# A change to a kernel

A Trainium2 kernel in raw Bass for eight cores. Each change is traced through the code before it is run; then its result is given, and at the end why.

## The inputs

From the reference program:

~~~python
D_MODEL = 1024
BATCH = 1
SEQ = 1024
DEPTH = 1
PLE_DIM = 256
EPS = 1e-6
RG_WIDTH = 512
RG_BLOCKS = 8
RG_BLOCK_DIM = RG_WIDTH // RG_BLOCKS
RG_CONV = 4
RG_C = 8.0
FOX_HEADS = 8
FOX_HEAD_DIM = 64
FOX_WIDTH = FOX_HEADS * FOX_HEAD_DIM
FOX_QBLOCK = 128
FOX_F_BIAS = 3.0
ML_HEADS = 4
ML_HEAD_DIM = 128
ML_WIDTH = ML_HEADS * ML_HEAD_DIM
ML_CHUNK = 128
ML_F_BIAS = 3.0
MIX_WIDTH = RG_WIDTH + FOX_WIDTH + ML_WIDTH
IN_SIZES = (RG_WIDTH, RG_WIDTH,
            FOX_WIDTH, FOX_WIDTH, FOX_WIDTH, FOX_HEADS, FOX_WIDTH,
            ML_WIDTH, ML_WIDTH, ML_WIDTH, ML_HEADS, ML_HEADS, ML_WIDTH, ML_WIDTH)
IN_WIDTH = sum(IN_SIZES)
kernel_name = "hybrid_rglru_fox_mlstm_parallel_heads"
_drawn_inputs = setup_inputs
def setup_inputs(seed: int = 0) -> dict:
    key = jax.random.key(seed)
    ks = jax.random.split(key, 20)
    def nrm(k, shape, scale):
        return scale * jax.random.normal(k, shape, jnp.float32)
    u = jax.random.uniform(ks[10], (DEPTH, RG_WIDTH), jnp.float32, minval=0.9, maxval=0.999)
    a0 = u ** (1.0 / RG_C)
    rg_lambda = jnp.log(a0) - jnp.log1p(-a0)
    return {
        "x": nrm(ks[0], (BATCH, SEQ, D_MODEL), 1.0),
        "p": nrm(ks[1], (DEPTH, BATCH, SEQ, PLE_DIM), 1.0),
        "norm_g": 1.0 + nrm(ks[2], (DEPTH, D_MODEL), 0.02),
        "w_in": nrm(ks[3], (DEPTH, D_MODEL, IN_WIDTH), D_MODEL ** -0.5),
        "rg_conv_w": nrm(ks[4], (DEPTH, RG_CONV, RG_WIDTH), RG_CONV ** -0.5),
        "rg_conv_b": nrm(ks[5], (DEPTH, RG_WIDTH), 0.01),
        "rg_wa": nrm(ks[6], (DEPTH, RG_BLOCKS, RG_BLOCK_DIM, RG_BLOCK_DIM), RG_BLOCK_DIM ** -0.5),
        "rg_ba": nrm(ks[7], (DEPTH, RG_WIDTH), 0.01),
        "rg_wx": nrm(ks[8], (DEPTH, RG_BLOCKS, RG_BLOCK_DIM, RG_BLOCK_DIM), RG_BLOCK_DIM ** -0.5),
        "rg_bx": nrm(ks[9], (DEPTH, RG_WIDTH), 0.01),
        "rg_lambda": rg_lambda,
        "fox_b_f": FOX_F_BIAS + nrm(ks[11], (DEPTH, FOX_HEADS), 0.5),
        "fox_q_g": 1.0 + nrm(ks[12], (DEPTH, FOX_HEAD_DIM), 0.02),
        "fox_k_g": 1.0 + nrm(ks[13], (DEPTH, FOX_HEAD_DIM), 0.02),
        "ml_b_i": nrm(ks[14], (DEPTH, ML_HEADS), 0.5),
        "ml_b_f": ML_F_BIAS + nrm(ks[15], (DEPTH, ML_HEADS), 0.5),
        "w_out": nrm(ks[16], (DEPTH, MIX_WIDTH, D_MODEL), (MIX_WIDTH ** -0.5) * ((2 * DEPTH) ** -0.5)),
        "ple_norm_g": 1.0 + nrm(ks[17], (DEPTH, D_MODEL), 0.02),
        "w_ple_gate": nrm(ks[18], (DEPTH, D_MODEL, D_MODEL), D_MODEL ** -0.5),
        "w_ple": nrm(ks[19], (DEPTH, PLE_DIM, D_MODEL), 0.5 * PLE_DIM ** -0.5),
    }
def setup_inputs(seed=0):
    import zlib
    import numpy as np
    out = dict(_drawn_inputs(seed))
    spreads = {}
    factors = {'rg_conv_b': 4.632,
     'rg_ba': 64.0,
     'rg_bx': 64.0,
     'fox_b_f': 25.064,
     'fox_q_g': 8.0,
     'fox_k_g': 8.0,
     'ml_b_f': 21.477,
     'ple_norm_g': 64.0}
    for name, (base, spread) in spreads.items():
        noise = np.random.default_rng([zlib.crc32(name.encode()), seed]).standard_normal(out[name].shape)
        drawn = base * np.exp(spread * noise) if base else spread * noise
        out[name] = __import__('jax').numpy.asarray(drawn.astype(out[name].dtype))
    for name, factor in factors.items():
        out[name] = (out[name] * factor).astype(out[name].dtype)
    return out
~~~

## The kernel

This version passes the check below. Parts that the changes do not touch are left out, as marked.

~~~python
from contextlib import ExitStack
import concourse.bass as bass
from concourse import mybir
ALU = mybir.AluOpType
ACT = mybir.ActivationFunctionType
AX_X = mybir.AxisListType.X
F32 = mybir.dt.float32
FR = mybir.dt.float32r
CORES = 8
P = 128
S = 1024
D = 1024
KD = D // P
HALF = 512
NB = S // P
OWN = NB - 1
OWN0 = OWN * P
PLE = 256
KP = PLE // P
EPS = 1e-6
KB = 1024
BIG = 1e30
RG_T = 4
RG_C = 8.0
FOX_H, FOX_D = 8, 64
FOX_R = FOX_D + 1
ML_H = 4
CH = 128
CV = CH + 2
NG = 16
ALL_GROUPS = ("fox_v", "rg_x", "ml_a", "ml_b", "fox_k")
OWN_GROUPS = ("ml_q", "fox_q", "ml_o", "ml_gate", "rg_gate", "fox_gate")
RING, OWN_RING = 10, 4
N_MAIN = KD * len(ALL_GROUPS)
TAIL = [("in", 4, k) for k in range(4, KD)] + [("in", 5, k) for k in range(KD)]
TAIL += [("w_out", r, h) for r in (8, 9, 10, 11, 0, 1, 2, 3, 4, 5) for h in range(2)]
TAIL += [("w_out", r, h) for h in range(2) for r in (6, 7)]
N_TAIL = len(TAIL)
H_ORDER = [i // 2 + KD // 2 * (i % 2) for i in range(KD)]
GATE = [(r, h) for r in H_ORDER[:4] for h in range(2)] + [(r, h) for h in range(2) for r in H_ORDER[4:]]
EARLY, N_LATE = 3, 11
LATE = [("w_gate", r, h) for r, h in GATE[:N_LATE]]
LOW_POOL = (3, 5, 7, 9)
LOW_DVE = tuple(n for n in range(N_LATE) if n not in LOW_POOL)
TAIL += [("w_gate", r, h) for r, h in GATE[N_LATE:]]
T_GATE = N_MAIN + N_TAIL
N_GATE = len(TAIL) - N_TAIL
TAIL_LAST = {3: 1, KD + 3: 2}
SPLIT_AT = {0: (2,), 1: (3,), 3: (4,), 4: (5,), 7: (6, 7), 8: (8,), **{n - 1: (n,) for n in range(10, N_TAIL)}, 9: (9, 10)}
OWN_STEPS = [("in", g, k) for g in range(4) for k in range(KD)] + [("in", 4, k) for k in range(4)]
O_RG, O_PLE = 4 * KD, len(OWN_STEPS)
OWN_STEPS += [("ple", h, k) for h in range(2) for k in range(KP)]
BESIDE = [("own", O_RG + j) for j in range(4)] + [("tail", n) for n in range(N_TAIL)]
N_BESIDE = len(BESIDE) - 4
OWN_LAST = {KD * g + KD - 1: g + 1 for g in range(4)}
OWN_AT = {
    1: {1: 0, 3: 1, 5: 2, 7: 3, 11: 4, 14: 5, 17: 6, 20: 7},
    2: {7 + 3 * i: 8 + i for i in range(KD)},
    3: {},
    4: {**{1 + 3 * i: 16 + i for i in range(KD)}, **{31 + 2 * i: 24 + i for i in range(KD)}},
}
SCORES_AT = (7, 10, 12, 15, 17, 20, 22, 25)
PT_AT = (*SCORES_AT[1:], 28)
AV_AT = (*(i + 1 for i in SCORES_AT[1:]), 30)
EARLY_AT = {9: 0, 14: 1, 19: 2}
LATE_AT = {31: (3,), 32: (4,), 33: (5,), 35: (6,)}
C_NG, C_PG, C_CW, C_CB, C_BA, C_BX, C_LAM, C_QG, C_KG, C_TINY, C_EPS, C_VP = 0, 8, 16, 32, 36, 40, 44, 48, 49, 50, 51, 52
N_PRM = 60
G_BIAS, G_VALID, G_PAD, G_KEEP = 0, 16, 24, 32
N_GC = 96
RD, RA = 12, 14
MD = 8
GD_RAW, GD_LOGS, GD_WEIGHTS, GD_MAXIMA, N_GD = 4, 8, 22, 26, 32
def bc(ap, n):
    return ap.unsqueeze(2).broadcast_to([ap.shape[0], ap.shape[1], n])
def bc1(ap, n):
    return ap.unsqueeze(1).broadcast_to([ap.shape[0], n, ap.shape[1]])
def chunks(group, first=0, end=KD):
    return range(KD * group + first, KD * group + end)
def main_freed(n):
    g, k = divmod(n, KD)
    if n >= N_MAIN:
        i = n - N_MAIN
        return ("last", TAIL_LAST[i]) if i in TAIL_LAST else ("tail", i + 1 - sum(1 for j in TAIL_LAST if j < i))
    if g == 0:
        return ("unit", KD) if k == KD - 1 else ("step", k + 1)
    if g == 1:
        return ("unit", KD + k + 1) if k % 2 else ("step", KD - 1 + k // 2 + 1)
    return ("unit", KD * (g + 1)) if k == KD - 1 else ("step", KD - 1 + RG_T + (KD - 1) * (g - 2) + k + 1)
def own_freed(j):
    if j in OWN_LAST:
        return "unit", OWN_LAST[j]
    return "step", j + 1 - sum(1 for i in OWN_LAST if i < j)
def load_order():
    order = [("main", n) for n in range(KD, RING)] + [("own", j) for j in range(OWN_RING)]
    order += [("main", n + RING) for n in range(KD)]
    for g in range(1, len(ALL_GROUPS)):
        for i in range(NB * KD):
            unit, k = divmod(i, KD)
            if g == 1 and unit % 2 and k in (3, 7):
                order.append(("main", KD + unit - 1 + k // 4 + RING))
            if g > 1 and unit == NB - 1:
                order.append(("main", KD * g + k + RING))
            if i in OWN_AT[g]:
                order.append(("own", OWN_AT[g][i] + OWN_RING))
    order += [("late", n) for n in range(EARLY)]
    for i, (kind, n) in enumerate(BESIDE):
        order.append(("main", N_MAIN + n + RING) if kind == "tail" else ("own", n + OWN_RING))
        if SCORES_AT[-1] <= i < SCORES_AT[-1] + N_LATE - EARLY:
            order.append(("late", EARLY + i - SCORES_AT[-1]))
    order += [("main", N_MAIN + n + RING) for n in range(N_TAIL, len(TAIL))]
    return [(kind, n) for kind, n in order if n < {"main": N_MAIN + len(TAIL), "own": len(OWN_STEPS), "late": N_LATE}[kind]]
def hybrid(nc, io):
    ctx = ExitStack()
    with ctx:
        BASE = 16512
        top = nc.sbuf_usable_end
        ctx.enter_context(nc.sbuf_tensor("arena", [P, (top - BASE - 96) // 4], F32))
        def at(name, shape, dt, off):
            size = 4
            for n in shape[1:]:
                size *= n
            assert BASE + off + size <= top, (name, off, size)
            return nc.alloc_sbuf_tensor_at(name, shape, dt, offset=BASE + off)
        def sem(name):
            return ctx.enter_context(nc.semaphore(name))
        xh = at("xh", [P, KD, S], FR, 0)
        xl = at("xl", [P, KD, S], FR, 32 * KB)
        o = 64 * KB
        main_h = [at(f"main_h{i}", [P, HALF], FR, o + 4 * KB * i) for i in range(RING)]
        main_l = [at(f"main_l{i}", [P, HALF], FR, o + 4 * KB * i + 2 * KB) for i in range(RING)]
        main_raw = [at(f"main_raw{i}", [P, HALF], F32, o + 4 * KB * i + 2 * KB) for i in range(RING)]
        o += 4 * KB * RING
        own_h = [at(f"own_h{i}", [P, HALF], FR, o + 4 * KB * i) for i in range(OWN_RING)]
        own_l = [at(f"own_l{i}", [P, HALF], FR, o + 4 * KB * i + 2 * KB) for i in range(OWN_RING)]
        own_raw = [at(f"own_raw{i}", [P, HALF], F32, o + 4 * KB * i + 2 * KB) for i in range(OWN_RING)]
        o += 4 * KB * OWN_RING
        RK = o
        xraw = [at(f"xraw{n}", [P, HALF], F32, RK + 2 * KB * n) for n in range(2 * KD)]
        zx = [at(f"zx{c}", [P, S], F32, RK + 4 * KB * c) for c in range(3)]
        xc = [at(f"xc{i}", [P, S], F32, RK + (12 + 4 * i) * KB) for i in range(2)]
        ra = at("ra", [P, S], F32, RK + 20 * KB)
        ri = at("ri", [P, S], F32, RK + 24 * KB)
        wad = at("wad", [P, 2, RG_T, P], F32, RK + 28 * KB)
        keys = at("keys", [FOX_R, FOX_H, S], F32, RK)
        late_at = [(28 * KB, 44 * KB), (48 * KB, 52 * KB), (56 * KB, 60 * KB)]
        late_at += [(RK + 4 * KB * i, RK + 4 * KB * i + 2 * KB) for i in range(N_LATE - EARLY)]
        late_h = [at(f"late_h{i}", [P, HALF], FR, a) for i, (a, b) in enumerate(late_at)]
        late_l = [at(f"late_l{i}", [P, HALF], FR, b) for i, (a, b) in enumerate(late_at)]
        late_raw = [at(f"late_raw{i}", [P, HALF], F32, b) for i, (a, b) in enumerate(late_at)]
        RV = RK + 32 * KB
        xn = [at(f"xn{i}", [P, D], F32, RV + 4 * KB * i) for i in range(4)]
        vals = at("vals", [P, NB, HALF], F32, RV)
        yh = [at(f"yh{i}", [P, 4, P], FR, 4 * KB * i) for i in range(3)]
        yl = [at(f"yl{i}", [P, 4, P], FR, 32 * KB + 4 * KB * i) for i in range(3)]
        x_own = [at(f"x_own{h}", [P, HALF], F32, (20 + 4 * h) * KB) for h in range(2)]
        RB = RV + 16 * KB
        wg = at("wg", [P, KD, 96], FR, RB)
        wg_raw = at("wg_raw", [P, KD, NG], F32, RB + 3 * KB)
        gx = at("gx", [96, S], F32, RB + 4224)
        dg = at("dg", [P, NB, P], F32, RB + 8 * KB + 256)
        kn = [at(f"kn{i}", [P, FOX_H, FOX_R], F32, RB + 2112 * i) for i in range(2)]
        sq = at("sq", [P, HALF], F32, RB + 4224)
        tok = at("tok", [P, HALF], F32, RB + 4224 + 2 * KB)
        tokg = at("tokg", [P, HALF], F32, RB + 4224 + 4 * KB)
        probs = at("probs", [P, S], F32, RB)
        probsT = at("probsT", [P, NB, P], F32, RB + 4 * KB)
        mg_t = at("mg_t", [P, HALF], F32, RB + 8 * KB)
        fox_o = at("fox_o", [P, HALF], F32, RB + 10 * KB)
        ht = at("ht", [P, D], F32, RB + 4 * KB)
        th = at("th", [P, D], F32, RB + 8 * KB)
        o = RB + 12 * KB + 256
        cst = at("cst", [P, 4, P], F32, o)
        ident, mask, tri, ones = [cst[:, i, :] for i in range(4)]
        zeros = cst[0:1, :, :].rearrange("p i c -> p (i c)")[:, 1:P + 1]
        prm = at("prm", [P, N_PRM], F32, o + 2 * KB)
        pre = at("pre", [P, 32], F32, o + 2 * KB + 256)
        stat = at("stat", [P, 5, NB], F32, o + 2 * KB + 384)
        rstd, eps_r, half_r, rk_scale, quarter_r = [stat[:, i, :] for i in range(5)]
        x_sums = quarter_r
        o += 2 * KB + 544
        col_c = at("col_c", [P, NB, FOX_H], F32, o)
        col_w = at("col_w", [P, ML_H, OWN], F32, o + 256)
        col_kw = at("col_kw", [P, ML_H, OWN], F32, o + 384)
        w_inter = at("w_inter", [P, ML_H], F32, o + 512)
        den_floor = at("den_floor", [P, ML_H], F32, o + 544)
        hs = at("hs", [P, 4, FOX_H], F32, o + 576)
        fox_max = at("fox_max", [P, FOX_H], F32, o + 704)
        fox_den = at("fox_den", [P, FOX_H], F32, o + 736)
        ml_den = at("ml_den", [P, ML_H], F32, o + 768)
        fin = at("fin", [P, 4], F32, o + 800)
        o += 832
        pT_raw = at("pT_raw", [P, KP, P], F32, o)
        kw = [at(f"kw{i}", [P, 2, CH], F32, o + 1 * KB * i) for i in range(2)]
        vt = [at(f"vt{i}", [P, 2, CV], F32, o + 2 * KB + 1056 * i) for i in range(2)]
        o += 2 * KB + 2112
        ml_qT = at("ml_qT", [P, ML_H, CH], F32, o)
        ml_og = at("ml_og", [P, HALF], F32, o + 2 * KB)
        hT_h = at("hT_h", [P, KD, P], FR, o)
        o += 2 * KB
        gz = at("gz", [P, NG, NB], F32, o)
        gl = at("gl", [P, 12, NB], F32, o + 512)
        gf = at("gf", [P, 12, NB], F32, o + 896)
        gi = at("gi", [P, FOX_H, NB], F32, o + 1280)
        lw = at("lw", [P, ML_H, NB], F32, o + 1536)
        sfx = at("sfx", [P, ML_H, OWN], F32, o + 1664)
        gm = at("gm", [P, 1], F32, o + 1824)
        msp = at("msp", [P, ML_H], F32, o + 1856)
        wi = at("wi", [P, ML_H], F32, o + 1888)
        df = at("df", [P, ML_H], F32, o + 1920)
        o += 2 * KB
        fox_g = at("fox_g", [P, HALF], F32, o)
        ml_c = at("ml_c", [P, 2, CV], F32, o + 2 * KB)
        own_kT = at("own_kT", [P, 2, CH], F32, o + 2 * KB + 1056)
        tsp = at("tsp", [P, ML_H, P], F32, o)
        peak = at("peak", [P, P], F32, o + 2 * KB)
        zr = at("zr", [P, P], F32, o + 2 * KB + 512)
        mxw = at("mxw", [P, 96 + 2 * ML_H], F32, o + 3 * KB)
        o += 4 * KB + 32
        ml_e = at("ml_e", [P, ML_H, CH], F32, o)
        gc = at("gc", [P, N_GC], F32, o)
        y_rg = at("y_rg", [P, RG_T, P], F32, o + 2 * KB)
        pT_h = at("pT_h", [P, KP, P], FR, o + 4 * KB)
        pT_l = at("pT_l", [P, KP, P], FR, o + 5 * KB)
        o += 6 * KB
        rstd_row = at("rstd_row", [P, S], F32, o)
        qT = at("qT", [P, FOX_H, P], F32, o)
        hT_l = at("hT_l", [P, KD, P], FR, o)
        ml_n = at("ml_n", [P, ML_H, CV], F32, o + 4 * KB)
        pS = ctx.enter_context(nc.psum_tensor("pS", [P, 2 * HALF], F32))
        pA0, pA1, pO, pT, pC, pV = [ctx.enter_context(nc.psum_tensor(n, [P, HALF], F32))
                                    for n in ("pA0", "pA1", "pO", "pT", "pC", "pV")]
        pA = [pA0, pA1]
        FOX_K_BANK = [(pA0, pA1, pV)[b % 3] for b in range(NB)]
        V_BANK = [pA0[:, :], pA1[:, :], pO[:, :], pT[:, :], pC[:, :], pV[:, :], pS[:, 0:HALF], pS[:, HALF:]]
        l_prm, l_cst, l_wad, l_gc, l_wg, l_pT, l_xo, l_out = [sem(n) for n in (
            "params_loaded", "consts_loaded", "rg_weights_loaded", "gate_consts_loaded", "gate_weights_loaded", "p_loaded",
            "own_x_loaded", "out_saved")]
        l_x = [sem(f"xT_loaded{n}") for n in range(2 * KD)]
        l_xn = [sem(f"x_loaded{i}") for i in range(4)]
        l_main = [sem(f"weights_loaded{i}") for i in range(RING)]
        l_own = [sem(f"own_weights_loaded{i}") for i in range(OWN_RING)]
        l_late = [sem(f"late_weights_loaded{i}") for i in range(N_LATE)]
        s_oh, s_osp, s_wg = sem("own_weights_hi"), sem("own_weights_split"), sem("gate_weights_split")
        s_mu, s_ms, s_ts = sem("main_unit_done"), sem("main_chunk_used"), sem("tail_chunk_used")
        s_ou, s_os, s_tu = sem("own_unit_done"), sem("own_chunk_used"), sem("tail_unit_done")
        s_rp, s_g, s_rgp = sem("rstd_spread"), sem("gate_rows_done"), sem("rg_gates_done")
        s_gt, s_gs, s_gb = sem("gate_rows_transposed"), sem("gate_sums_done"), sem("ml_max_spread")
        s_qt, s_rgt, s_kt, s_mqt = sem("q_transposed"), sem("rg_gate_transposed"), sem("k_transposed"), sem("ml_qT")
        s_sc, s_pt, s_av = sem("scores_done"), sem("probs_transposed"), sem("fox_head_done")
        s_okt, s_osc, s_oin = sem("own_k_transposed"), sem("own_scores_done"), sem("own_part_done")
        s_st, s_ix, s_yt = sem("ml_state_added"), sem("ml_inter_done"), sem("y_transposed")
        s_wo, s_ht, s_gp, s_pl = sem("w_out_done"), sem("h_transposed"), sem("gate_done"), sem("ple_done")
        s_mh, s_lh = sem("weights_hi"), sem("late_weights_hi")
        s_xh, s_xs, s_row, s_rr = sem("x_hi"), sem("x_squared"), sem("rstd_ready"), sem("rstd_row_saved")
        s_kr, s_pe, s_ga, s_gc = sem("k_rms"), sem("param_act"), sem("gate_act"), sem("gate_cols_saved")
        s_gx = sem("gate_rows_saved")
        s_ci, s_ra, s_vs, s_ea = sem("rg_conv_begun"), sem("rg_act"), sem("values_saved"), sem("ml_exponents_done")
        s_sq, s_ka, s_qs, s_ot = sem("squares_done"), sem("keys_saved_act"), sem("qT_saved"), sem("own_gate_act")
        s_tr = sem("own_T_saved")
        s_ex, s_p1 = sem("probs_done"), sem("probsT_saved_act")
        s_mv, s_mc, s_kTs, s_ins = sem("ml_v_ready"), sem("ml_state_saved"), sem("own_kT_saved"), sem("own_part_saved")
        s_pTh, s_yh = sem("pT_hi"), sem("y_hi")
        s_hs, s_hq, s_hh, s_th = sem("h_rms"), sem("h_sumsq"), sem("hT_hi"), sem("gate_tanh")
        s_msp, s_lsp, s_lsd = sem("weights_split"), sem("late_weights_split"), sem("late_weights_split_dve")
# ... lines 266 to 290 left out
        def slot(what):
            kind, n = what
            if kind == "late":
                return late_h[n], late_l[n]
            return (main_h[n % RING], main_l[n % RING]) if kind == "main" else (own_h[n % OWN_RING], own_l[n % OWN_RING])
# ... lines 296 to 360 left out
            def step(bank, st_h, st_l, mv_h, mv_l, first, last):
                mm(bank, st_h, mv_h, start=first, stop=False)
                mm(bank, st_h, mv_l, start=False, stop=False)
                return mm(bank, st_l, mv_h, start=False, stop=last)
            def half(h):
                return slice(h * HALF, (h + 1) * HALF)
# ... lines 367 to 382 left out
            def rstd_rows():
                pe.wait_ge(l_cst, 16)
                pe.wait_ge(s_dg, 1)
                for h, bank in enumerate((pT, pC)):
                    pe.wait_ge(s_vs, 4 + h)
                    mm(bank[:, :], ones, dg[:, 4 * h:4 * h + 4, :].rearrange("p b t -> p (b t)"), start=True, stop=True)\
                        .then_inc(s_rp, 1)
            def own(j):
                pe.wait_ge(s_osp, j + 1)
                hi, lo = slot(("own", j))
                _, a, b = OWN_STEPS[j]
                if b == 0:
                    pe.wait_ge(*((s_vs, 3), (s_ot, 1), (s_kn, 1), (s_ot, 2), (s_og, 1))[a])
                last = step(pO[:, :], xh[:, b, OWN0:], xl[:, b, OWN0:], hi[:, :], lo[:, :], b == 0, b == KD - 1)
                last.then_inc(s_ou if j in OWN_LAST else s_os, 1)
# ... lines 398 to 418 left out
            def ple_step(h, k):
                j = O_PLE + KP * h + k
                pe.wait_ge(s_osp, j + 1)
                if k == 0:
                    pe.wait_ge(*((s_fo, 5), (s_yl, 4))[h])
                if h == 0 and k == 0:
                    pe.wait_ge(s_pTl, 1)
                hi, lo = slot(("own", j))
                last = step((pO, pV)[h][:, :], pT_h[:, k, :], pT_l[:, k, :], hi[:, :], lo[:, :], k == 0, k == KP - 1)
                if k == KP - 1:
                    last.then_inc(s_pl, 1)
# ... lines 430 to 466 left out
            def rg_gates(c, h):
                if c == 0 and h == 0:
                    pe.wait_ge(l_wad, 16)
                    pe.wait_ge(s_vs, NB)
                pe.wait_ge(s_cv, 6 * c + 3 * h + 3)
                for gate in range(2):
                    if h:
                        pe.wait_ge(s_ra, RA * c + 1 + gate)
                    elif c:
                        pe.wait_ge(s_ra, RA * (c - 1) + 3 + gate)
                    mm(pS[:, half(gate)], wad[:, gate, c, :], xc[c % 2][:, half(h)], start=True, stop=True).then_inc(s_rgp, 1)
            def gate_rows():
                pe.wait_ge(s_wg, 3)
                pe.wait_ge(s_rr, 2)
                pe.wait_ge(s_vs, 6)
                for h, bank in enumerate((pC, pV)):
                    for k in range(KD):
                        mm(bank[0:96, :], wg[:, k, :], xh[:, k, half(h)], start=(k == 0), stop=False)
                        last = mm(bank[0:96, :], wg[:, k, :], xl[:, k, half(h)], start=False, stop=(k == KD - 1))
                    last.then_inc(s_g, 1)
            def gate_columns():
                pe.wait_ge(s_gx, 2)
                for b in range(NB):
                    last = mm(pV[:, 2 * NG * b:2 * NG * (b + 1)], gx[:, b * P:(b + 1) * P], ident[0:96, 0:2 * NG], start=True, stop=True)
                last.then_inc(s_gt, 1)
            def gate_sums():
                pe.wait_ge(s_gd, GD_LOGS)
                logs = gf[:, :, :].rearrange("p c b -> p (c b)")
                mm(pV[:, 0:64], tri, logs[:, 0:64], start=True, stop=False)
                mm(pV[:, 0:64], ones, gi[:, :, :].rearrange("p c b -> p (c b)"), start=False, stop=True)
                mm(pV[:, 64:96], tri, logs[:, 64:96], start=True, stop=True)
                mm(pV[:, 96:128], ones, logs[:, 64:96], start=True, stop=True).then_inc(s_gs, 1)
            def gate_maxima():
                pe.wait_ge(s_gd, GD_WEIGHTS)
                tp(pV[0:96, 128:256], mxw[:, 0:96], ident)
                tp(pV[0:96, 256:384], mxw[:, ML_H:96 + ML_H], ident).then_inc(s_gs, 1)
            def gate_spread():
                pe.wait_ge(s_gd, GD_MAXIMA)
                pe.wait_ge(s_rr, 2)
                mm(pT[:, :], ones[0:ML_H, :], tsp[0:ML_H, :, :].rearrange("p h t -> p (h t)"), start=True, stop=True)
                mm(pV[:, 384:388], ones[0:ML_H, :], msp[0:ML_H, :], start=True, stop=True)
                mm(pV[:, 388:392], peak[0:ML_H, :], ident[0:ML_H, 0:ML_H], start=True, stop=True).then_inc(s_gb, 1)
            def q_transposes(r):
                pe.wait_ge(s_kn, 1)
                pe.wait_ge(*((s_ins, 1) if r == 0 else (s_qs, 1)))
                for i in range(4):
                    last = tp(pT[0:FOX_R, i * P:(i + 1) * P], kn[0][:, 4 * r + i, :], ident)
                last.then_inc(s_qt, 1)
            def four_transposes(src, after, count):
                for wait in after:
                    pe.wait_ge(*wait)
                for i in range(4):
                    last = tp(pT[:, i * P:(i + 1) * P], src[:, i * P:(i + 1) * P], ident)
                last.then_inc(count, 1)
            def k_transposes(b):
                pe.wait_ge(s_kn, b + 2)
                for r in range(2):
                    if b == 0:
                        pe.wait_ge(s_ra, RA * (RG_T - 1) + 3 + r)
                    else:
                        pe.wait_ge(*((s_ka, b) if r == 0 else (s_kd, b)))
                    for i in range(4):
                        last = tp(pS[0:FOX_R, (4 * r + i) * P:(4 * r + i + 1) * P], kn[(b + 1) % 2][:, 4 * r + i, :], ident)
                    last.then_inc(s_kt, 1)
            def scores(h):
                if h == 0:
                    pe.wait_ge(s_ka, NB)
                    pe.wait_ge(s_kd, NB)
                    pe.wait_ge(s_qs, 2)
                else:
                    pe.wait_ge(s_ex, h)
                mm(pS[:, half(0)], qT[0:FOX_R, h, :], keys[:, h, half(0)], start=True, stop=True)
                mm(pS[:, half(1)], qT[0:FOX_R, h, :], keys[:, h, half(1)], start=True, stop=False)
                mm(pS[:, OWN0:], ident, mask, start=False, stop=True).then_inc(s_sc, 1)
            def probs_transposes(h, r):
                pe.wait_ge(s_ex, h + 1)
                if r == 0:
                    pe.wait_ge(*((s_p0, h) if h else (s_md, 4)))
                else:
                    pe.wait_ge(*((s_p1, h) if h else (s_mc, 2)))
                for i in range(4):
                    j = 4 * r + i
                    last = tp((pT, pC)[r][:, i * P:(i + 1) * P], probs[:, j * P:(j + 1) * P], ident)
                last.then_inc(s_pt, 1)
            def fox_head(h):
                pe.wait_ge(s_p0, h + 1)
                pe.wait_ge(s_p1, h + 1)
                if h == 0:
                    pe.wait_ge(s_vs, NB)
                    pe.wait_ge(s_yl, 1)
                if h == 4:
                    pe.wait_ge(s_yr, 1)
                at, cols = slice(h % 4 * FOX_D, (h % 4 + 1) * FOX_D), slice(h * FOX_D, (h + 1) * FOX_D)
                for j in range(NB):
                    last = mm((pV, pO)[h // 4][:, at], probsT[:, j, :], vals[:, j, cols], start=(j == 0), stop=(j == NB - 1))
                last.then_inc(s_av, 1)
            def own_k_transposes(q, after):
                pe.wait_ge(s_mk, NB * q + 1)
                pe.wait_ge(*after)
                for i in range(2):
                    last = tp(pT[:, i * P:(i + 1) * P], kw[0][:, i, :], ident)
                last.then_inc(s_okt, 1)
            def own_scores(q, after):
                pe.wait_ge(s_kTs, q + 1)
                pe.wait_ge(*after)
                for i in range(2):
                    last = mm(pT[:, i * P:(i + 1) * P], own_kT[:, i, :], ml_qT[:, 2 * q + i, :], start=True, stop=True)
                last.then_inc(s_osc, 1)
            def own_part(q, after):
                pe.wait_ge(s_oe, q + 1)
                pe.wait_ge(s_mv, NB * q + 1)
                pe.wait_ge(*after)
                for i in range(2):
                    last = mm(pT[:, i * CV:(i + 1) * CV], own_kT[:, i, :], vt[0][:, i, :], start=True, stop=True)
                last.then_inc(s_oin, 1)
# ... lines 582 to 596 left out
            def inter(q, after):
                pe.wait_ge(s_mc, q + 1)
                pe.wait_ge(*after)
                for i in range(2):
                    last = mm(pT[:, i * CV:(i + 1) * CV], ml_qT[:, 2 * q + i, :], ml_c[:, i, :], start=True, stop=True)
                last.then_inc(s_ix, 1)
            def ml_y_transposes():
                pe.wait_ge(s_md, 2 * MD)
                pe.wait_ge(s_kn, NB + 1)
                for i in range(ML_H):
                    last = tp(pV[:, i * P:(i + 1) * P], ml_n[:, i, 0:CH], ident)
                last.then_inc(s_yt, 1)
            def rg_gate_transposes():
                pe.wait_ge(s_og, 3)
                for i in range(4):
                    last = tp(pO[:, i * P:(i + 1) * P], mg_t[:, i * P:(i + 1) * P], ident)
                last.then_inc(s_rgt, 1)
            def fox_y_transposes(r):
                pe.wait_ge(s_fo, 3 * r + 3)
                if r:
                    pe.wait_ge(s_yl, 3)
                for i in (2 * r, 2 * r + 1):
                    last = tp(pV[:, i * P:(i + 1) * P], fox_o[:, i * P:(i + 1) * P], ident)
                last.then_inc(s_yt, 1)
            def phase(g, blocks, extra):
                for i in range(NB * KD):
                    unit, k = divmod(i, KD)
                    for job in extra.get(i, ()):
                        job()
                    if g == 1:
                        rg_step(unit, k)
                    else:
                        main(g, unit, k, blocks[unit])
                    if i in OWN_AT[g]:
                        own(OWN_AT[g][i])
# ... lines 632 to 684 left out
            def h_transposes(r):
                pe.wait_ge(s_h, r + 1)
                for i in range(4):
                    k = 4 * r + i
                    last = tp((pT, pC)[r][:, i * P:(i + 1) * P], ht[:, k * P:(k + 1) * P], ident)
                last.then_inc(s_ht, 1)
# ... lines 691 to 709 left out
        def _(act):
            af = nc.scalar.activation
            def half(h):
                return slice(h * HALF, (h + 1) * HALF)
            act.dma_start(prm[:, :], io["prm"]).then_inc(l_prm, 16)
            nc.scalar.preload_act_table_set("natural_log_exp_and_others")
            def main_hi(*chunks):
                for n in chunks:
                    i = n % RING
                    act.wait_ge(l_main[i], 16 * (n // RING + 1))
                    af(main_h[i][:, :], main_raw[i][:, :], ACT.Copy).then_inc(s_mh, 1)
# ... lines 721 to 745 left out
            def values(b):
                act.wait_ge(s_mu, b + 1)
                af(vals[:, b, :], V_BANK[b], ACT.Identity, scale=rstd[:, b:b + 1]).then_inc(s_vs, 1)
# ... lines 749 to 755 left out
            def rg_conv(c):
                if c > 1:
                    act.wait_ge(s_rd, RD * (c - 2) + 11)
                for h in range(2):
                    act.wait_ge(s_zx, 2 * c + h + 1)
                    af(xc[c % 2][:, half(h)], zx[c % 3][:, half(h)], ACT.Identity, bias=prm[:, C_CB + c:C_CB + c + 1],
                       scale=prm[:, C_CW + 12 + c:C_CW + 13 + c]).then_inc(s_ci, 1)
            def rg_sigmoids(c):
                for h in range(2):
                    for gate, (to, bias) in enumerate(((ra, C_BA), (ri, C_BX))):
                        act.wait_ge(s_rgp, 4 * c + 2 * h + gate + 1)
                        if c == 0 and h == 0 and gate == 0:
                            act.wait_ge(s_pd, 2)
                        if c and h == 0 and gate == 0:
                            act.wait_ge(s_rd, RD * (c - 1) + 11)
                        af(to[:, half(h)], pS[:, half(gate)], ACT.Tanh, bias=prm[:, bias + c:bias + c + 1], scale=0.5)\
                            .then_inc(s_ra, 1)
            def rg_decays(c):
                if c == 0:
                    act.wait_ge(s_pd, 15)
                for h in range(2):
                    act.wait_ge(s_rd, RD * c + 1 + 2 * h)
                    af(zx[c % 3][:, half(h)], ra[:, half(h)], ACT.Tanh, scale=pre[:, 24 + c:25 + c]).then_inc(s_ra, 1)
                for h in range(2):
                    act.wait_ge(s_ra, RA * c + 5 + h)
                    af(ra[:, half(h)], ra[:, half(h)], ACT.Exp, scale=pre[:, 28 + c:29 + c]).then_inc(s_ra, 1)
            def rg_logs(c):
                nc.scalar.preload_act_table_set("natural_log_exp_and_others")
                for h in range(2):
                    act.wait_ge(s_rd, RD * c + 2 + 2 * h)
                    act.wait_ge(s_ra, RA * c + 5 + h)
                    af(ri[:, half(h)], zx[c % 3][:, half(h)], ACT.Ln, bias=prm[:, C_TINY:C_TINY + 1], scale=2.0)\
                        .then_inc(s_ra, 1)
                    act.wait_ge(s_ra, RA * c + 9 + 2 * h)
                    af(zx[c % 3][:, half(h)], zx[c % 3][:, half(h)], ACT.Ln, bias=cst[:, 3, 0:1]).then_inc(s_ra, 1)
            def rg_roots(c):
                for h in range(2):
                    act.wait_ge(s_rd, RD * c + 6 + h)
                    af(ri[:, half(h)], ri[:, half(h)], ACT.Exp, scale=0.5).then_inc(s_ra, 1)
# ... lines 795 to 830 left out
            def squares(bank, count, value, n):
                act.wait_ge(count, value)
                if n:
                    act.wait_ge(s_kq, 2 * n - 1)
                af(sq[:, :], bank[:, :], ACT.Square).then_inc(s_sq, 1)
            def inverse_roots(n):
                rs = hs[:, 2 * (n % 2) + 1, :]
                act.wait_ge(s_kq, 2 * n + 2)
                if n > 1:
                    act.wait_ge(s_kn, n - 1)
                af(rs, hs[:, 2 * (n % 2), :], ACT.Ln).then_inc(s_kr, 1)
                act.wait_ge(s_kr, 2 * n + 1)
                af(rs, rs, ACT.Exp, scale=-0.5).then_inc(s_kr, 1)
            def gate_parts(done, bank, value, tanh):
                act.wait_ge(*done)
                af(value[:, :], bank[:, :], ACT.Identity, scale=r_own).then_inc(s_ot, 1)
                af(tanh[:, :], bank[:, :], ACT.Tanh, scale=half_r[:, OWN:OWN + 1]).then_inc(s_ot, 1)
            def queries_out(r):
                act.wait_ge(s_qt, r + 1)
                act.wait_ge(s_pd, 15)
                af(qT[0:FOX_R, 4 * r:4 * r + 4, :].rearrange("p h t -> p (h t)"), pT[0:FOX_R, :], ACT.Identity,
                   scale=pre[0:FOX_R, 0:1]).then_inc(s_qs, 1)
            def keys_out(b):
                act.wait_ge(s_kt, 2 * b + 1)
                if b == 0:
                    act.wait_ge(s_rd, RD * RG_T)
                af(keys[:, 0:4, b * P:(b + 1) * P], pS[0:FOX_R, 0:HALF].rearrange("p (h t) -> p h t", t=P), ACT.Copy)\
                    .then_inc(s_ka, 1)
            def ml_values(q, unit):
                act.wait_ge(s_mu, (2 + q) * NB + unit + 1)
                if unit == 2:
                    act.wait_ge(s_oin, q + 1)
                elif unit > 2 or q:
                    act.wait_ge(s_st, OWN * q + unit - 2 if unit > 2 else OWN - 1 + unit)
                else:
                    act.wait_ge(s_vo, 1)
                b = OWN if unit == 0 else unit - 1
                af(vt[unit % 2][:, :, 0:CH], pA[unit % 2][:, 2 * CH:].rearrange("p (h e) -> p h e", e=CH), ACT.Identity,
                   scale=rstd[:, b:b + 1]).then_inc(s_mv, 1)
            def probabilities(h):
                act.wait_ge(s_nm, h + 1)
                act.wait_ge(*((s_pt, 2 * h) if h else (s_kt, 2 * NB)))
                af(probs[:, :], pS[:, :], ACT.Exp, bias=fox_max[:, h:h + 1], accum_out=fox_den[:, h:h + 1])\
                    .then_inc(s_ex, 1)
            def probs_out(h):
                act.wait_ge(s_pt, 2 * h + 2)
                if h:
                    act.wait_ge(s_av, h)
                af(probsT[:, 4:8, :].rearrange("p j t -> p (j t)"), pC[:, :], ACT.Copy).then_inc(s_p1, 1)
            def own_keys_out(q):
                act.wait_ge(s_okt, q + 1)
                af(own_kT[:, :, :].rearrange("p h t -> p (h t)"), pT[:, 0:2 * CH], ACT.Copy).then_inc(s_kTs, 1)
            def own_part_out(q):
                act.wait_ge(s_oin, q + 1)
                af(ml_n[:, 2 * q:2 * q + 2, :].rearrange("p h e -> p (h e)"), pT[:, 0:2 * CV], ACT.Copy).then_inc(s_ins, 1)
            def state_out(q):
                act.wait_ge(s_st, OWN * (q + 1))
                if q:
                    act.wait_ge(s_ix, 1)
                af(ml_c[:, :, :].rearrange("p h e -> p (h e)"), pC[:, 0:2 * CV], ACT.Copy).then_inc(s_mc, 1)
            def y_out(wait, to, bank):
                act.wait_ge(*wait)
                af(to.rearrange("p e t -> p (e t)"), bank, ACT.Copy).then_inc(s_yh, 1)
# ... lines 894 to 952 left out
            def late_hi(*chunks):
                for n in chunks:
                    act.wait_ge(l_late[n], 16)
                    af(late_h[n][:, :], late_raw[n][:, :], ACT.Copy).then_inc(s_lh, 1)
            for i in range(N_BESIDE):
# ... lines 958 to 968 left out
                if i == 34:
                    y_out((s_yt, 3), yh[1][:, 2:4, :], pV[:, 2 * P:])
                main_hi(*(N_MAIN + n for n in SPLIT_AT.get(i, ())))
                if i in EARLY_AT:
                    late_hi(EARLY_AT[i])
                if i == 11:
                    act.wait_ge(s_og, 2)
# ... lines 976 to 1012 left out
        def _(dve):
            v = nc.vector
            stt = v.scalar_tensor_tensor
            def half(h):
                return slice(h * HALF, (h + 1) * HALF)
# ... lines 1018 to 1022 left out
            def main_lo(*chunks):
                for n in chunks:
                    i = n % RING
                    dve.wait_ge(s_mh, n + 1)
                    v.tensor_tensor(main_l[i][:, :], main_raw[i][:, :], main_h[i][:, :], ALU.subtract).then_inc(s_msp, 1)
            steps = [0]
            def small(ins):
                steps[0] += 1
                ins.then_inc(s_pd, 1)
                dve.wait_ge(s_pd, steps[0])
# ... lines 1033 to 1075 left out
            def rg_input(u):
                c, h = divmod(u, 2)
                dve.wait_ge(s_mu, NB + u + 1)
                dve.wait_ge(s_rr, h + 1)
                v.tensor_tensor(zx[c % 3][:, half(h)], pA[h][:, :], rstd_row[:, half(h)], ALU.mult).then_inc(s_zx, 1)
            def rg_conv(c, h):
                dve.wait_ge(s_ci, 2 * c + 1 + h)
                for j in range(1, 4):
                    if j > 1:
                        dve.wait_ge(s_cv, 6 * c + 3 * h + j - 1)
                    lo, hi = (j, HALF) if h == 0 else (HALF, S)
                    tap = C_CW + 4 * (3 - j) + c
                    stt(xc[c % 2][:, lo:hi], zx[c % 3][:, lo - j:hi - j], prm[:, tap:tap + 1], xc[c % 2][:, lo:hi],
                        ALU.mult, ALU.add).then_inc(s_cv, 1)
            def rg_gate(c):
                for h in range(2):
                    dve.wait_ge(s_ra, RA * c + 1 + 2 * h)
                    v.tensor_scalar(ra[:, half(h)], ra[:, half(h)], -1.0, 1.0, ALU.max, ALU.add)\
                        .then_inc(s_rd, 1)
                    dve.wait_ge(s_ra, RA * c + 2 + 2 * h)
                    stt(xc[c % 2][:, half(h)], ri[:, half(h)], 1.0, xc[c % 2][:, half(h)], ALU.add, ALU.mult)\
                        .then_inc(s_rd, 1)
            def rg_starts(c):
                dve.wait_ge(s_ra, RA * c + 8)
                starts = ra[:, :].rearrange("p (b t) -> p b t", t=P)[:, :, 0]
                v.tensor_tensor(starts, starts, prm[:, C_VP:C_VP + NB], ALU.mult).then_inc(s_rd, 1)
            def rg_quotients(c):
                for h in range(2):
                    dve.wait_ge(s_ra, RA * c + 10 + 2 * h)
                    v.tensor_tensor(ri[:, half(h)], ri[:, half(h)], zx[c % 3][:, half(h)], ALU.subtract).then_inc(s_rd, 1)
            def rg_scan(c):
                for h in range(2):
                    dve.wait_ge(s_ra, RA * c + 13 + h)
                    x_c = xc[c % 2][:, half(h)]
                    stt(x_c, x_c, 0.5, ri[:, half(h)], ALU.mult, ALU.mult).then_inc(s_rd, 1)
                    dve.wait_ge(s_rd, RD * c + 8 + 2 * h)
                    z = zx[c % 3]
                    v.tensor_tensor_scan(z[:, half(h)], ra[:, half(h)], x_c, z[:, HALF - 1:HALF] if h else 0.0,
                                         ALU.mult, ALU.add).then_inc(s_rd, 1)
                dve.wait_ge(s_rd, RD * c + 11)
                v.tensor_copy(y_rg[:, c, :], zx[c % 3][:, OWN0:]).then_inc(s_rd, 1)
            gd = [0]
            def gate(ins):
                gd[0] += 1
                ins.then_inc(s_gd, 1)
                dve.wait_ge(s_gd, gd[0])
# ... lines 1122 to 1126 left out
            def gates_raw():
                dve.wait_ge(s_gt, 1)
                dve.wait_ge(l_gc, 16)
                parts = pV[:, 0:2 * NG * NB].rearrange("p (b c) -> p c b", c=2 * NG)
                gate(v.tensor_copy(gz[:, :, :], parts[:, NG:, :]))
                gate(v.tensor_tensor(gz[:, :, :], parts[:, 0:NG, :], gz[:, :, :], ALU.add))
                gate(v.tensor_tensor(gz[:, :, :], gz[:, :, :], bc1(rstd, NG), ALU.mult))
                gate(v.tensor_tensor(gz[:, :, :], gz[:, :, :], bc(gc[:, G_BIAS:G_BIAS + NG], NB), ALU.add))
            def gates_logs():
                dve.wait_ge(s_ga, 3)
                gate(stt(gf[:, :, :], gz[:, 0:12, :], 0.0, gl[:, :, :], ALU.min, ALU.subtract))
                gate(v.tensor_tensor(gf[:, :, :], gf[:, :, :], bc1(valid, 12), ALU.mult))
                fox = gf[:, 0:FOX_H, :].rearrange("p c b -> p (c b)")
                through = gi[:, :, :].rearrange("p c b -> p (c b)")
                gate(v.tensor_tensor_scan(through, gc[:, G_KEEP:G_KEEP + 64], fox, 0.0, ALU.mult, ALU.add))
                gate(v.tensor_tensor(through, through, fox, ALU.subtract))
# ... lines 1143 to 1156 left out
            def gates_maxima():
                dve.wait_ge(s_gs, 2)
                dve.wait_ge(s_init, 1)
                gate(v.tensor_reduce(gm[0:ML_H, :], pV[0:ML_H, 128:256], AX_X, ALU.max))
                gate(v.tensor_tensor_scan(peak[0:ML_H, :], zr[0:ML_H, :], pV[0:ML_H, 256:384], gm[0:ML_H, :], ALU.add, ALU.max))
                gate(v.tensor_tensor(tsp[0:ML_H, :, :], bc1(peak[0:ML_H, :], ML_H), bc(ident[0:ML_H, 0:ML_H], P), ALU.mult))
                gate(v.tensor_scalar(msp[0:ML_H, :], ident[0:ML_H, 0:ML_H], gm[0:ML_H, :], None, ALU.mult))
            def gates_exponents():
                dve.wait_ge(s_gb, 1)
                v.tensor_tensor(ml_e[:, :, :], pT[:, :].rearrange("p (h t) -> p h t", t=P), bc(lw[:, :, OWN], P), ALU.max)\
                    .then_inc(s_eb, 1)
                m, t_own = pV[:, 384:388], pV[:, 388:392]
                gate(v.tensor_copy(wi[:, :], m))
                gate(v.tensor_copy(df[:, :], t_own))
                gate(v.tensor_tensor(df[:, :], df[:, :], within[:, :, OWN], ALU.add))
                gate(v.tensor_scalar(df[:, :], df[:, :], -1.0, 88.0, ALU.mult, ALU.min))
                gate(v.tensor_tensor(earlier, earlier, bc(wi[:, :], OWN), ALU.subtract))
                gate(v.tensor_tensor(wi[:, :], wi[:, :], t_own, ALU.subtract))
            def col_weights():
                dve.wait_ge(s_gc, 1)
                v.tensor_tensor(col_kw[:, :, :], col_w[:, :, :], bc1(rk_scale[:, 0:OWN], ML_H), ALU.mult)
                dve.wait_ge(s_ea, ML_H)
                v.tensor_tensor(ml_e[:, :, :], ml_e[:, :, :], bc1(tri, ML_H), ALU.mult).then_inc(s_ed, 1)
# ... lines 1180 to 1244 left out
            def keys_out(b):
                dve.wait_ge(s_kt, 2 * b + 2)
                v.tensor_copy(keys[:, 4:8, b * P:(b + 1) * P], pS[0:FOX_R, HALF:].rearrange("p (h t) -> p h t", t=P))\
                    .then_inc(s_kd, 1)
            def maxima(h):
                m = fox_max[:, h:h + 1]
                dve.wait_ge(s_sc, h + 1)
                v.tensor_reduce(m, pS[:, :], AX_X, ALU.max).then_inc(s_mx, 1)
                dve.wait_ge(s_mx, h + 1)
                v.tensor_scalar(m, m, -1.0, None, ALU.mult).then_inc(s_nm, 1)
            def probs_out(h):
                dve.wait_ge(s_pt, 2 * h + 1)
                if h:
                    dve.wait_ge(s_av, h)
                v.tensor_copy(probsT[:, 0:4, :].rearrange("p j t -> p (j t)"), pT[:, :]).then_inc(s_p0, 1)
            def weight_scores(q):
                dve.wait_ge(s_osc, q + 1)
                dve.wait_ge(s_ed, 1)
                v.tensor_tensor(own_kT[:, :, :], pT[:, 0:2 * P].rearrange("p (h t) -> p h t", t=P),
                                ml_e[:, 2 * q:2 * q + 2, :], ALU.mult).then_inc(s_oe, 1)
            def y_low(n, to, bank, high):
                dve.wait_ge(s_yh, n + 1)
                v.tensor_tensor(to.rearrange("p e t -> p (e t)"), bank, high.rearrange("p e t -> p (e t)"), ALU.subtract)\
                    .then_inc(s_yl, 1)
            def ml_sum(q):
                dve.wait_ge(s_ix, q + 1)
                dve.wait_ge(s_ins, q + 1)
                for i in range(2):
                    hh = 2 * q + i
                    stt(ml_n[:, hh, :], pT[:, i * CV:(i + 1) * CV], w_inter[:, hh:hh + 1], ml_n[:, hh, :], ALU.mult,
                        ALU.add).then_inc(s_md, 1)
# ... lines 1276 to 1343 left out
            def fox_out(r):
                heads, cols = slice(4 * r, 4 * r + 4), slice(2 * P * r, 2 * P * r + 2 * P)
                dve.wait_ge(s_ex, 4 * r + 4)
                v.reciprocal(fox_den[:, heads], fox_den[:, heads]).then_inc(s_fo, 1)
                dve.wait_ge(s_fo, 3 * r + 1)
                dve.wait_ge(s_av, 4 * r + 4)
                v.tensor_tensor(fox_o[:, cols].rearrange("p (h d) -> p h d", d=FOX_D), (pV, pO)[r][:, 0:2 * P].rearrange(
                    "p (h d) -> p h d", d=FOX_D), bc(fox_den[:, heads], FOX_D), ALU.mult).then_inc(s_fo, 1)
                dve.wait_ge(s_fo, 3 * r + 2)
                stt(fox_o[:, cols], fox_o[:, cols], 0.5, fox_g[:, cols], ALU.mult, ALU.mult).then_inc(s_fo, 1)
            def late_lo(*chunks):
                for n in chunks:
                    dve.wait_ge(s_lh, n + 1)
                    v.tensor_tensor(late_l[n][:, :], late_raw[n][:, :], late_h[n][:, :], ALU.subtract).then_inc(s_lsd, 1)
            for i in range(N_BESIDE):
# ... lines 1359 to 1386 left out
                if i == 34:
                    y_low(3, yl[1][:, 2:4, :], pV[:, 2 * P:], yh[1][:, 2:4, :])
                main_lo(*(N_MAIN + n for n in SPLIT_AT.get(i, ())))
                if i in EARLY_AT:
                    late_lo(EARLY_AT[i])
                if i == 35:
                    late_lo(4, 6)
# ... lines 1394 to 1413 left out
def build_program(bacc):
    nc = bacc("TRN2", target_bir_lowering=False, num_devices=CORES)
    shapes = {"xT": [D, S], "x": [NB, P, D], "gc": [P, N_GC], "pT": [PLE, P], "prm": [P, N_PRM], "cst": [P, 4, P],
              "wad": [P, 2, RG_T, P], "w_gates": [P, KD, NG], "w_all": [len(ALL_GROUPS), D, HALF],
              "w_own": [len(OWN_GROUPS), D, HALF], "w_out": [12 * P, D], "w_gate": [D, D], "w_ple": [PLE, D]}
    io = {name: nc.dram_tensor(f"in_{name}", shape, F32, kind="ExternalInput").ap() for name, shape in shapes.items()}
    io["out"] = nc.dram_tensor("out", [P, D], F32, kind="ExternalOutput").ap()
    hybrid(nc, io)
    return nc
def kernel(x, p, norm_g, w_in, rg_conv_w, rg_conv_b, rg_wa, rg_ba, rg_wx, rg_bx, rg_lambda, fox_b_f, fox_q_g, fox_k_g,
# ... lines 1424 to 1441 left out
    def columns(a):
        return np.asarray(a).reshape(-1, P).T
    def head(a):
        out = np.zeros((P, 1), f32)
        out[:FOX_D, 0] = np.asarray(a)[0]
        return out
# ... lines 1448 to 1459 left out
    for c in range(CORES):
# ... lines 1461 to 1465 left out
        before = np.zeros((P, NB), f32)
# ... lines 1467 to 1469 left out
        gc = np.tile(np.concatenate([gate_bias, valid, (valid - 1.0) * BIG, keep.ravel()]).astype(f32), (P, 1))
# ... lines 1471 to 1479 left out
~~~

## The check

Each version is built for the chip and then run in the instruction-level simulator with its race detector on. The run must end, and the outputs must be finite and agree with the reference within bounds. A version can fail by a data race, a semaphore race, a deadlock, NaN or inf, wrong values, a read of memory that it has not written, or a refusal by the build. The simulator fills memory that was never written with NaN and refuses most reads of bytes that still belong to an earlier tile.

## Change 1, to the kernel above

~~~diff
--- before.py
+++ after.py
@@ -46,7 +46,7 @@
 T_GATE = N_MAIN + N_TAIL
 N_GATE = len(TAIL) - N_TAIL
 TAIL_LAST = {3: 1, KD + 3: 2}
-SPLIT_AT = {0: (2,), 1: (3,), 3: (4,), 4: (5,), 7: (6, 7), 8: (8,), **{n - 1: (n,) for n in range(10, N_TAIL)}, 9: (9, 10)}
+SPLIT_AT = {0: (2,), 1: (3,), 3: (4,), 4: (5,), 7: (6, 7), 10: (8, 9), 11: (10, 11), 12: (12, 13), **{n - 1: (n,) for n in range(14, N_TAIL)}}
 OWN_STEPS = [("in", g, k) for g in range(4) for k in range(KD)] + [("in", 4, k) for k in range(4)]
 O_RG, O_PLE = 4 * KD, len(OWN_STEPS)
 OWN_STEPS += [("ple", h, k) for h in range(2) for k in range(KP)]
@@ -62,7 +62,7 @@
 SCORES_AT = (7, 10, 12, 15, 17, 20, 22, 25)
 PT_AT = (*SCORES_AT[1:], 28)
 AV_AT = (*(i + 1 for i in SCORES_AT[1:]), 30)
-EARLY_AT = {9: 0, 14: 1, 19: 2}
+EARLY_AT = {14: 0, 17: 1, 19: 2}
 LATE_AT = {31: (3,), 32: (4,), 33: (5,), 35: (6,)}
 C_NG, C_PG, C_CW, C_CB, C_BA, C_BX, C_LAM, C_QG, C_KG, C_TINY, C_EPS, C_VP = 0, 8, 16, 32, 36, 40, 44, 48, 49, 50, 51, 52
 N_PRM = 60
~~~

### Trace

1. Hunk 1 rewrites `SPLIT_AT`, the table of iterations at which ScalarE (`main_hi`) and VectorE (`main_lo`) split tail chunks. It touches the `main_*` ring, `s_mh` and `s_msp`. Hunk 2 changes `EARLY_AT` from {9: 0, 14: 1, 19: 2} to {14: 0, 17: 1, 19: 2}. It touches `late_h/l[0..2]`, `s_lh` and `s_lsd`. No shape or address changes.

2. Does the new table name every chunk once, in order? `N_TAIL` = 4 + 8 + 20 + 4 = 36. The old table ran 2, 3, 4, 5, then 6,7 at 7, 8 at 8, 9,10 at 9, then n at n-1. The new one is 0:(2), 1:(3), 3:(4), 4:(5), 7:(6,7), 10:(8,9), 11:(10,11), 12:(12,13), 13:(14) up to 34:(35). The comprehension's keys start at 13, so none overwrites an explicit key. Keys 8 and 9 vanish, and `SPLIT_AT.get(i, ())` gives an empty tuple there. Both queues loop over `range(N_BESIDE)` = 0..35, so key 34 is reached. Coverage is complete and ascending.

3. Do the counters still match? `dve.wait_ge(s_mh, n + 1)` needs ScalarE to raise `s_mh` in chunk order. The Trainium skill's PSUM page says ScalarE and VectorE queues are strict FIFO, and the increment sits on the activation itself. Tail 8 is n = 40 + 8 = 48, slot 8, with its load wait at 16 * 5 = 80. Tail 13 is n = 53, slot 3, wait 96. These values depend on n, not on the iteration, so they are unchanged.

4. Could slots be overwritten while splitting is late? Tail 8's slot is refilled by n = 58, and the entry `("main", N_MAIN + n + RING)` is paired with `main_freed`, which counts PE use. PE use follows `s_msp`. The body of `load` is left out, but its printed order and release function do not depend on `SPLIT_AT`. A delayed split delays the PE and hence the refill; no new access order arises.

5. Does lateness close a cycle? `BESIDE` holds four own steps, then tail n at item n + 4. Tail 8 is used at item 12 and is now split at iteration 10; tail 9 at item 13. Tails 10,11 at items 14,15 are split at 11; tails 12,13 at items 16,17 at 12; tail 14 at item 18 at 13. From there the old lead of five items returns.

6. The tightest place is iteration 10: would anything ScalarE or VectorE does before that split need the PE past tail 8? `TAIL_LAST` gives tail 3 (item 7) and tail 11 (item 15). The first gate's completion needs only tail 3. `SCORES_AT` puts scores 0 and 1 at items 7 and 10, and `PT_AT[0]` is 10, `AV_AT[0]` is 11. All lie before item 12; tails 6 and 7, at items 10 and 11, were split at iteration 7. Scores 2 falls on item 12, and it waits `s_ex` 2, from the softmax of head 1.

7. At iteration 11 `act.wait_ge(s_og, 2)` stands after `main_hi`, so chunks 10 and 11 are released on ScalarE before that wait. Even if work there followed item 13, tails 8 and 9 were split at 10. The second unit at item 15 needs tail 11, split at 11. At iteration 12 work would have to need item 16 to block chunks 12 and 13. The `beside` body and the loop heads are partly left out, so the exact placing of the softmax jobs stays unseen; the printed tables show no backward edge.

8. Do the early late chunks still arrive in order? 0, 1, 2 at 14, 17, 19, then `LATE_AT` from 31. `late_lo` waits `s_lh >= n + 1`: 1, 2, 3. VectorE's `s_lsd` order stays 0, 1, 2, 4, 6 and so on. `late_lo(4, 6)` remains at 35.

9. Do later writes to `late_h[0]` (28 KB, `xh` chunk 7, first half) meet a new owner? `yh` ends at 12 KB and `x_own` fills 20 to 28 KB, so neither overlaps. Own columns of `xh` chunk 7 begin at 28 KB + 3584 B, above the 2 KB slot. `late_h[1]` at 48 KB and `late_l[1]` at 52 KB, and chunk 2 at 56 and 60 KB, likewise take only the first 2 KB of `xl` chunks; `yl` ends at 44 KB, exactly where `late_l[0]` begins. Moving the writes later adds distance from old readers of `xh`.

10. The consumers, the `w_gate` steps, come after the tail, well past iteration 19. Nothing changes in arithmetic or in accumulation order.

11. The riskiest point is chunk 8, now split only two items before use. `10: (8, 9)` against item 12, with scores 1 and the first transposes at item 10, closes it on the printed lines. The unseen loop heads leave some doubt about a deadlock. The forecast is a pass.

Verdict before the run: it passes the check (chance of passing: 86 in 100).

### Result

The version passed the check.

## Why change 1 passed

A near version read memory that it had not written, or went out of bounds:

~~~text
RuntimeError: Attempt to read data for sbuf tensor main_l1_62 (id: 20) accessed memory that's potentially conflicting with
  - main_raw1_72 (line 124, 
~~~

From that version to this one:

~~~diff
--- before.py
+++ after.py
@@ -47,5 +47,5 @@
 N_GATE = len(TAIL) - N_TAIL
 TAIL_LAST = {3: 1, KD + 3: 2}
-SPLIT_AT = {0: (2,), 1: (3,), 3: (4,), 4: (5,), 7: (6, 7), 10: (8, 9), 11: (10,), 12: (11, 12), **{n - 1: (n,) for n in range(13, N_TAIL)}}
+SPLIT_AT = {0: (2,), 1: (3,), 3: (4,), 4: (5,), 7: (6, 7), 10: (8, 9), 11: (10, 11), 12: (12, 13), **{n - 1: (n,) for n in range(14, N_TAIL)}}
 OWN_STEPS = [("in", g, k) for g in range(4) for k in range(KD)] + [("in", 4, k) for k in range(4)]
 O_RG, O_PLE = 4 * KD, len(OWN_STEPS)
~~~

The break could come from the dict literal `SPLIT_AT`: a later key replaces an earlier one silently, and that is the Python rule that decides the case. Here the explicit keys end at `12: (12, 13)`, and `range(14, N_TAIL)` makes keys 13 to 34. Nothing is replaced, so chunks 2 to 35 are each split once, in ascending order.

The near version wrote `12: (11, 12)` and then `range(13, N_TAIL)`, whose first entry is `12: (13,)`. That entry replaces the explicit one, so tails 11 and 12 are never split. Tail 11 is n = 40 + 11 = 51, slot 1. `main_raw1` and `main_l1` share one address, so without `main_lo` that half of the slot holds only the loaded raw data. The semaphores count totals: VectorE's split of n = 53 waits for `s_mh` 54, reached after n = 55, and then raises `s_msp` to 52, the count that n = 51 would have given. The tensor engine's wait is not printed; it likely asks for 52 and passes. The message fits: a read of `main_l1_62` meets bytes of `main_raw1_72`. It names the buffers; that the chunk is tail 11 is likely.

In the starting kernel the override was intended: `9: (9, 10)` stands after the comprehension and replaces its `9: (10,)`.

The trace in hindsight. Step 2 decided it: it expanded the table and noted that "the comprehension's keys start at 13, so none overwrites an explicit key", which is exactly what the near version violates.

Step 9 is false in "`x_own` fills 20 to 28 KB": each `x_own` is `[P, HALF]`, 2 KB, so they cover 20 to 22 and 24 to 26 KB. It is also false in "`yh` ends at 12 KB" and "`yl` ends at 44 KB": each of these is `[P, 4, P]`, also 2 KB, so `yh` ends at 10 KB and `yl` at 42 KB, which is 2 KB below `late_l[0]`. The conclusion there survives.

The rule for the split-to-use waits in steps 4 and 5 rests partly on the left-out `beside` and `load`, and step 7 on the left-out parts of the `beside` loops. The pass settles the deadlock doubt of steps 7 and 11 for the simulated run; a chip was not run.

To carry over. When a schedule table mixes explicit keys with a `**` comprehension, expand it and check that every chunk appears exactly once in order, because a repeated key drops work silently while total-count waits can still be met by later chunks.
